# Two-layer transformer trunk with three attention kinds and gated feed-forward layers

A Trainium2 kernel in raw Bass, and a series of changes to it. Each change is traced through the code, then its result is given.

The kernel runs two layers over 512 positions of width 1024, and each layer takes its 16 heads as eight pairs: layer 0 has four "stick" pairs and then four "dil" pairs, and layer 1 has eight "fox" pairs. Operands are split into a high and a low part kept in float32r buffers, so that the products on the tensor engine keep more precision. The function `pieces` makes the four scaled query and key pieces of a pair: a high part, a low part and, for some pieces, a duplicate, counted in `qk_hi_ready`, `qk_lo_ready` and `qk_dup_ready`. The sync engine loads weights, the tensor engine computes products into PSUM, and the scalar, vector and GpSimd engines share the elementwise work. Each engine has its own instruction stream with loops over the pairs, and counted semaphores with thresholds that grow with the pair index j order them.

## The inputs

The reference program's inputs, by name, type and shape:

~~~text
x: float32 [1, 512, 1024]
norm_mix: float32 [2, 1024]
w_qkv_even: float32 [1, 1024, 3072]
w_o_even: float32 [1, 1024, 1024]
w_qkvf_odd: float32 [1, 1024, 3088]
b_forget: float32 [1, 16]
w_o_odd: float32 [1, 1024, 1024]
norm_ffn: float32 [2, 1024]
w_ffn_in: float32 [2, 1024, 5632]
w_ffn_out: float32 [2, 2816, 1024]
norm_final: float32 [1024]
~~~

## The kernel

This version passes the check below. Parts that the changes do not touch are left out, as marked.

~~~python
from contextlib import ExitStack
import numpy as np
import concourse.bass as bass
from concourse import mybir
F32 = mybir.dt.float32
F32R = mybir.dt.float32r
BF16 = mybir.dt.bfloat16
ALU = mybir.AluOpType
ACT = mybir.ActivationFunctionType
AX = mybir.AxisListType.X
P = 128
D, T, DH, DFF, DEPTH = 1024, 512, 64, 2816, 2
NB = D // P
NT = T // P
NF = DFF // P
NPAIR = D // (2 * DH)
HEADS = 2 * NPAIR
STICK = NPAIR // 2
SCALE = DH ** -0.5
EPS = 1e-5
THETA = 500000.0
ROT = DH // 4
CONSTS = 7
MASKED = -1e30
POOL_OUT = 2
JOB = 8 * P
KW = [T - b * P for b in range(NT)]
KO = [sum(KW[:b]) for b in range(NT)]
QW = [(b + 1) * P for b in range(NT)]
QO = [sum(QW[:b]) for b in range(NT)]
TRI = sum(KW)
PACK = {4 * P: (0, 0), 3 * P: (1, 0), P: (1, 3 * P), 2 * P: (2, 0)}
KR, QR = (2, 3, 1, 0), (1, 0, 2, 3)
SIGNALS, DONE, PASSED = 3, (1, 2, 2, 3), (1, 3, 3, 4)
JV, JQK, JO, JIN, NOUT = 8, 2 * NPAIR, NB, 2 * NF, 3
OUT_CHUNKS = [(0, 8), (8, 15), (15, 22)]
JATT = [JV + JQK + JO, JV + 1 + JQK + JO]
FILL = [(range(0, 2),), (range(2, 5), range(5, 7))]
JOB0 = [0, JATT[0] + JIN + NOUT * NB]
SWAP = [(i + ROT // 2) % ROT if i < ROT else i for i in range(32)]
def loop(eng, start, end, body):
    if end - start == 1:
        body(start)
    elif end > start:
        with eng.Fori(start, end) as i:
            body(i)
def blk(i):
    return bass.ds(i, 1)
def trunk(nc, xt_d, gains_d, wa0_d, wa1_d, wf_d, win_d, wout_d, bf_d, rope_d, mult_d, masks_d, out_d):
    ctx = ExitStack()
    with ctx:
        def sb(name, shape, dt=F32):
            return ctx.enter_context(nc.sbuf_tensor(name, shape, dt))
        def bank(name):
            return ctx.enter_context(nc.psum_tensor(name, [P, T], F32))
        def sem(name):
            return ctx.enter_context(nc.semaphore(name))
# ... lines 58 to 63 left out
        f_hi = sb("f_hi", [P, NF * T], F32R)
        f_lo = sb("f_lo", [P, NF * T], F32R)
        used = [0]
        def parts(n, *shape):
            a, used[0] = used[0], used[0] + n
            assert used[0] <= NF * T
            return f_hi[:, a:a + n], f_lo[:, a:a + n]
        o_hi, o_lo = (v.rearrange("p (c t) -> p c t", c=NB) for v in parts(NB * T))
        pt = [parts(TRI) for _ in range(2)]
        sp_hi, sp_lo = parts(TRI)
        st, mv, mv2, st2 = (parts(T) for _ in range(4))
        v_hi, v_lo = (v.rearrange("p (c t) -> p c t", c=NT) for v in parts(NT * P))
        neg_tri, neg_one = parts(P)
        v32 = sb("v32", [P, NT, D])
        s32 = [sb(f"s32_{i}", [P, TRI]) for i in range(2)]
        tmp = sb("tmp", [P, T])
        tmp2 = sb("tmp2", [P, T])
        tmp3 = sb("tmp3", [P, T])
        col_tmp = sb("col_tmp", [P, NT])
        rms = sb("rms", [P, T])
        rms_col = sb("rms_col", [P, NT])
        cosr = sb("cosr", [P, T])
        sinr = sb("sinr", [P, T])
        mult = sb("mult", [P, T])
        ssq = sb("ssq", [P, T])
# ... lines 89 to 100 left out
        f_rows = nc.dram_tensor("f_rows", (2, 4, HEADS, T), F32).ap()
# ... lines 102 to 111 left out
        def zt(e, w):
            b, at = PACK[w]
            return zb[e][b][:, at:at + w]
        x_loaded = [sem(f"x_loaded{i}") for i in range(4)]
        gains_loaded, const_loaded, const_ready, ones_ready = (sem(n) for n in ("gains_loaded", "const_loaded", "const_ready", "ones_ready"))
        w_loaded = [sem("w_loaded0"), sem("w_loaded1")]
        w_hi_ready, w_lo_ready, job_done = sem("w_hi_ready"), sem("w_lo_ready"), sem("job_done")
        h_hi_ready, h_lo_ready, x_new = sem("h_hi_ready"), sem("h_lo_ready"), sem("x_new")
        sq_ready, ssq_ready, ssq_summed, ln_done, rms_ready = (sem(n) for n in ("sq_ready", "ssq_ready", "ssq_summed", "ln_done", "rms_ready"))
        v_ready = sem("v_ready")
        qk_scaled, qk_hi_ready, qk_lo_ready, qk_dup_ready = (sem(n) for n in ("qk_scaled", "qk_hi_ready", "qk_lo_ready", "qk_dup_ready"))
        vs_hi_ready, vs_ready = sem("vs_hi_ready"), sem("vs_ready")
        z_ready, abs_ready, exp_done, ln_ready = (sem(n) for n in ("z_ready", "abs_ready", "exp_done", "ln_ready"))
        sp_ready, sp_hi_ready, sp_lo_ready = sem("sp_ready"), sem("sp_hi_ready"), sem("sp_lo_ready")
        max_ready, rows_exp, rows_mult, rows_inv, rows_ready = (sem(n) for n in ("max_ready", "rows_exp", "rows_mult", "rows_inv", "rows_ready"))
        a_hi_ready, a_lo_ready = sem("a_hi_ready"), sem("a_lo_ready")
        second_ready, stick_exp, pt_hi_ready, pt_lo_ready = (sem(n) for n in ("second_ready", "stick_exp", "pt_hi_ready", "pt_lo_ready"))
        o_summed, o_hi_ready, o_lo_ready = sem("o_summed"), sem("o_hi_ready"), sem("o_lo_ready")
        g_scaled, g_sig, g_silu, u_scaled, act_ready, f_hi_ready, f_lo_ready = (sem(n) for n in (
            "g_scaled", "g_sig", "g_silu", "u_scaled", "act_ready", "f_hi_ready", "f_lo_ready"))
        fg_step, fg_act, rows_stored, rows_loaded = (sem(n) for n in ("fg_step", "fg_act", "rows_stored", "rows_loaded"))
        eps_ready, col_ready, rms_raw, newton = sem("eps_ready"), sem("col_ready"), sem("rms_raw"), sem("newton")
        rows_clear, pool_out_ready = sem("rows_clear"), sem("pool_out_ready")
        rope_shuffled, rope_sin, mv2_clear = sem("rope_shuffled"), sem("rope_sin"), sem("mv2_clear")
        rope_ready, out_ready, out_stored = sem("rope_ready"), sem("out_ready"), sem("out_stored")
        f_gate, f_sig, f_silu, f_up = s32[0][:, 0:T], s32[0][:, T:2 * T], s32[1][:, 0:T], s32[1][:, T:2 * T]
        fg_z, fg_soft, fg_sum, fg_one = (v[0:HEADS, :] for v in (f_gate, f_sig, f_silu, f_up))
        sin_q = ssq[:]
        y32 = v32[:].rearrange("p a b -> p (a b)").rearrange("p (m t) -> p m t", m=NB)
        g_job = JOB0[1]
        def gate_cols(w):
            return w[:, g_job % 2, :].rearrange("p (c n) -> p c n", c=NB)[:, :, 0:HEADS]
        tmp_r = [v[0:HEADS, :] for v in (sp_hi[:, 0:T], sp_hi[:, T:2 * T], sp_lo[:, 0:T], sp_lo[:, T:2 * T], pt[1][0][:, 0:T])]
        block = ctx.enter_context(nc.Block())
        def first_qk_job(L):
            return JOB0[L] + JV + L
        def out_job(L):
            return JOB0[L] + JATT[L] - JO
        def ffn_job(L):
            return JOB0[L] + JATT[L]
        def ffn_out_job(L):
            return ffn_job(L) + JIN
        def own(e):
            return slice(DH * e, DH * (e + 1))
        def other(e):
            return own(1 - e)
        def is_st(kind, i):
            return (i % 2 == 1) == (kind == "stick")
        def pieces(eng, f_hi_part, f_lo_part, f_dup, L, kind, jn, which):
            def tiles(i):
                e = i // 2
                return e, (tmp, tmp2)[i % 2], (st if is_st(kind, i) else mv)[e]
            if f_hi_part:
                for i in which:
                    e, t, to = tiles(i)
                    eng.wait_ge(qk_scaled, jn * 2 + (L * HEADS + 1 + i % 2))
                    if not isinstance(jn, int) or jn > 0:
                        eng.wait_ge(z_ready, jn * (2 * SIGNALS) + (L * HEADS + e - 1) * SIGNALS)
                    f_hi_part(to[own(e), :], t[own(e), :]).then_inc(qk_hi_ready, 1)
            if f_lo_part:
                for i in which:
                    e, t, hi = tiles(i)
                    eng.wait_ge(qk_hi_ready, jn * 4 + (4 * L * NPAIR + i + 1))
                    out = st[e][other(e), :] if is_st(kind, i) else mv2[e][own(e), :]
                    f_lo_part(out, t[own(e), :], hi[own(e), :].bitcast(F32)).then_inc(qk_lo_ready, 1)
            if f_dup:
                for i in which:
                    e, t, hi = tiles(i)
                    if not is_st(kind, i) or kind == "fox":
                        eng.wait_ge(qk_hi_ready, jn * 4 + (4 * L * NPAIR + i + 1))
                        out = st2[e][own(e), :] if is_st(kind, i) else mv[e][other(e), :]
                        f_dup(out, hi[own(e), :].bitcast(F32)).then_inc(qk_dup_ready, 1)
        @block.sync
        def _(sp):
            def load(n0, di, half, src, width=JOB):
                s = n0 % 2
                if n0 >= 2:
                    sp.wait_ge(w_hi_ready, di + (n0 - 1))
                    sp.wait_ge(w_lo_ready, di + (n0 - 1))
                sp.dma_start(w_raw[:, s, 0:width], src).then_inc(w_loaded[s], 16)
            def loads(n0, count, dram, first):
                def two(i):
                    for e in range(2):
                        load(n0 + e, i * 2, i, dram[blk(i * 2 + (first + e))].rearrange("o p n -> p (o n)"))
                loop(sp, 0, count // 2, two)
# ... lines 197 to 206 left out
            def f_load(j):
                for e in range(2):
                    for ab, rows in enumerate((st2[e], mv2[e])):
                        sp.dma_start(rows[DH * (1 - e):DH * (1 - e) + 4, :].bitcast(F32),
                                     f_rows[ab][:, blk(j * 2 + e), :].rearrange("r o t -> r (o t)")).then_inc(rows_loaded, 16)
# ... lines 212 to 233 left out
                    def pair(j):
                        for e in range(2):
                            r = JV + 5 + e
                            load(n + 1 + r, j * 2, j, wa[blk(j * 2 + r)].rearrange("o p n -> p (o n)"))
                        sp.wait_ge(z_ready, j * (2 * SIGNALS) + (HEADS + 2) * SIGNALS)
                        f_load(j + 1)
# ... lines 240 to 245 left out
                def two_tiles(i):
                    for e in range(2):
                        for c, (a, b) in enumerate(OUT_CHUNKS):
                            k = NOUT * e + c
                            load(no + k, i * 6, i * 3,
                                 wout_d[L][blk(i * 2 + e), :, a * P:b * P].rearrange("o p n -> p (o n)"), (b - a) * P)
# ... lines 252 to 260 left out
        def _(pe):
            mm = nc.tensor.matmul
            def job_ready(n0, di):
                pe.wait_ge(w_hi_ready, di + (n0 + 1))
                pe.wait_ge(w_lo_ready, di + (n0 + 1))
            def product(out, s, chunks, hi, lo, start=True, stop=True, wait=None, at=0, ends=True):
                for c, k in enumerate(chunks, at):
                    if wait:
# ... lines 269 to 275 left out
            def h_ready(stage):
                def wait(k):
                    pe.wait_ge(h_hi_ready, stage * NB + k + 1)
                    pe.wait_ge(h_lo_ready, stage * NB + k + 1)
                return wait
            def sum_squares(stage, cols):
                pe.wait_ge(ssq_ready, (stage + 1) * NB)
                last = mm(sums[:], ones[:], ssq[:], start=True, stop=True)
                if cols:
                    for t in range(NT):
                        last = mm(col_sums[:, t:t + 1], ssq[:, t * P:(t + 1) * P], ones[:, 0:1], start=True, stop=True)
                last.then_inc(ssq_summed, 1)
            def read(kind, S):
                if kind == "stick":
                    pe.wait_ge(stick_exp, S * NT + NT)
                else:
                    pe.wait_ge(pt_hi_ready, (S - 2 * STICK) * NT + NT)
                    pe.wait_ge(pt_lo_ready, (S - 2 * STICK) * NT + NT)
            def scores(kind, S, e):
                order = list(range(NT) if kind != "stick" else reversed(range(NT)))
# ... lines 296 to 323 left out
            def transposes(S, e):
                pe.wait_ge(rows_ready, (S - 2 * STICK) * NT + NT)
                for b in range(NT):
                    for k in reversed(range(b + 1)):
# ... lines 328 to 331 left out
            def second(kind, S, e):
                (suffix_sums if kind == "stick" else transposes)(S, e)
            def values(S, kind, e):
                hi, lo = pt[e]
                for n, b in enumerate(KR):
                    X = S if kind == "stick" else S - 2 * STICK
# ... lines 338 to 345 left out
                def wait(k):
                    pe.wait_ge(o_hi_ready, L * HEADS + 2 * k + 2)
                    pe.wait_ge(o_lo_ready, L * HEADS + 2 * k + 2)
# ... lines 349 to 352 left out
            def pair(L, kind, j, before=None, projects=2, first=False, fill=(), ropes=False):
                for e in range(2):
                    S = j * 2 + (L * HEADS + e)
                    pe.wait_ge(qk_lo_ready, j * 4 + (4 * L * NPAIR + 2 * e + 2))
                    pe.wait_ge(qk_dup_ready, j * 4 + (2 * NPAIR + 2 * e + 2) if kind == "fox" else j * 2 + (e + 1))
                    if e == 0 and kind == "fox":
                        pe.wait_ge(rows_loaded, j * 64 + 64)
                    if not first:
                        read(before, S - 2)
                    scores(kind, S, e)
                    if not (first and e == 0):
                        second(before if e == 0 else kind, S - 1, 1 - e)
                    if e < projects:
                        n0 = first_qk_job(L) + 3 + e
                        job_ready(n0, j * 2)
                        if ropes:
                            pe.wait_ge(rope_shuffled, j * 2 + (3 + e - 2 * STICK))
                        else:
                            pe.wait_ge(qk_scaled, j * 2 + (L * HEADS + 3 + e))
                        product(pb[:], n0 % 2, range(NB), h_hi, h_lo)
                    elif fill:
                        if fill[0][0] == 0:
                            pe.wait_ge(qk_scaled, (L + 1) * HEADS)
                        out_part(L, 0, fill[e - projects])
                    if not (first and e == 0):
                        if not first:
                            pe.wait_ge(o_hi_ready, S - 1)
                            pe.wait_ge(o_lo_ready, S - 1)
                        if e == 1:
                            pe.wait_ge(vs_ready, j + (L * NPAIR + 1))
                        values(S - 1, before if e == 0 else kind, 1 - e)
            pe.wait_ge(ones_ready, 1)
            for L in range(DEPTH):
# ... lines 386 to 435 left out
                S = (L + 1) * HEADS
# ... lines 437 to 446 left out
                def added(stage, i, e):
                    pe.wait_ge(x_new, i * 2 + ((stage - 1) * NB + e - 1))
                nj = out_job(L)
                def out_tiles(i):
                    for e in range(2):
                        added(stage + 1, i, e)
                        job_ready(nj + e, i * 2)
                        product(outs[e][:], (nj + e) % 2, range(NB), o_hi, o_lo)
                loop(pe, 1, NB // 2, out_tiles)
                nj = ffn_job(L)
                def in_tiles(i, first=False):
                    for e in range(2):
                        if not first:
                            pe.wait_ge(g_scaled, i * 2 + (L * NF + e - 1))
                        job_ready(nj + 2 * e, i * 4)
                        product(gate[e][:], nj % 2, range(NB), h_hi, h_lo, wait=h_ready(stage + 1) if first and e == 0 else None)
                        if first and e == 0:
                            sum_squares(stage + 1, False)
# ... lines 465 to 473 left out
                def f_ready(k):
                    pe.wait_ge(f_hi_ready, L * NF + k + 1)
                    pe.wait_ge(f_lo_ready, L * NF + k + 1)
                def ffn_tiles(i, first=False):
                    for e in range(2):
                        if not first:
                            added(stage + 2, i, e)
                        for c, (a, b) in enumerate(OUT_CHUNKS):
                            k = NOUT * e + c
                            job_ready(nj + k, i * 6)
                            product(outs[e][:], (nj + k) % 2, range(a, b), fh, fl, c == 0, c == NOUT - 1,
                                    f_ready if first and e == 0 else None)
                ffn_tiles(0, first=True)
                loop(pe, 1, NB // 2, ffn_tiles)
            sum_squares(2 * DEPTH, False)
        @block.scalar
        def _(act):
            f = nc.scalar.activation
            def alone():
                nc.scalar.nop(nofuse=True)
            def split(n0, di=0, half=0, width=JOB, view=None):
                s = n0 % 2
                act.wait_ge(w_loaded[s], half * 16 + 16 * (n0 // 2 + 1))
                if n0 >= 2:
                    act.wait_ge(job_done, di + (n0 - 1))
                view = view or (lambda w: w[:, s, 0:width])
                f(view(w_hi), view(w_raw), ACT.Copy).then_inc(w_hi_ready, 1)
            def squares(stage, m, e, first=False):
                if not first:
                    act.wait_ge(ssq_ready, m + (stage * NB - 1))
                    alone()
                f((tmp, tmp2)[e][:], x[:, m if isinstance(m, slice) else blk(m), :], ACT.Square).then_inc(sq_ready, 1)
            def gained(stage, m, e):
                g = gains[:, stage, blk(m)]
                if stage < 2 * DEPTH:
                    f(h_hi[:, blk(m), :], x[:, blk(m), :], ACT.Copy, scale=g).then_inc(h_hi_ready, 1)
                else:
                    f(y32[:, blk(m), :], x[:, blk(m), :], ACT.Copy, scale=g).then_inc(h_hi_ready, 1)
# ... lines 512 to 520 left out
            def heads_out(S, e, at):
                act.wait_ge(o_summed, S + 1)
                alone()
                r = slice(DH * e, DH * (e + 1))
                f(o_hi[r, at, :], ob[r, :], ACT.Copy).then_inc(o_hi_ready, 1)
            def finish(kind, S, e):
                for n, b in enumerate(KR):
                    act.wait_ge(second_ready, S * SIGNALS + DONE[n])
                    c = slice(KO[b], KO[b] + KW[b])
                    if kind == "stick":
                        f(s32[e][:, c], zt(e, KW[b]), ACT.Exp).then_inc(stick_exp, 1)
                    else:
                        f(pt[e][0][:, c], zt(e, KW[b]), ACT.Copy).then_inc(pt_hi_ready, 1)
            def hi_part(to, x):
                return f(to, x, ACT.Copy)
            def pair(L, kind, j, before=None, splits=True, last=False):
                for e in range(2):
                    S = j * 2 + (L * HEADS + e)
                    buf = s32[e]
                    if before:
                        heads_out(S - 2, e, blk(j - 1))
                    if e == 1:
                        f(v_hi[:], v32[:, :, bass.ds(j * P, P)], ACT.Copy).then_inc(vs_hi_ready, 1)
                    if splits and kind != "stick":
                        split(first_qk_job(L) + 4 + e, j * 2, j)
                    if kind == "stick":
                        for n, b in enumerate(KR):
                            act.wait_ge(z_ready, S * SIGNALS + DONE[n])
                            f(buf[:, KO[b]:KO[b] + KW[b]], zt(e, KW[b]), ACT.Abs).then_inc(abs_ready, 1)
                    if before or e == 1:
                        finish(before if e == 0 else kind, S - 1, 1 - e)
                    if kind != "stick":
                        X = S - 2 * STICK
                        for n, b in enumerate(QR):
                            act.wait_ge(max_ready, X * NT + PASSED[n])
                            sums = {"accum_out": rsum[:, b:b + 1]} if kind == "fox" else {}
                            f(buf[:, QO[b]:QO[b] + QW[b]], zt(e, QW[b]), ACT.Exp,
                              bias=nmax[:, b:b + 1], **sums).then_inc(rows_exp, 1)
                    if splits and kind != "stick" and not (last and e == 1):
                        pieces(act, hi_part, None, None, L, kind, j + 1, range(1, 4) if e else range(1))
                    if splits and kind == "stick":
                        split(first_qk_job(L) + 4 + e, j * 2, j)
                    if kind == "dil":
                        for n, b in enumerate(QR):
                            act.wait_ge(rows_inv, X * NT + (n + 1))
                            c = slice(QO[b], QO[b] + QW[b])
                            f(buf[:, c], buf[:, c], ACT.Copy, scale=rinv[:, b:b + 1]).then_inc(rows_ready, 1)
                    if kind == "stick":
                        for n, b in enumerate(KR):
                            act.wait_ge(abs_ready, S * NT + (n + 1))
                            c = slice(KO[b], KO[b] + KW[b])
                            f(buf[:, c], buf[:, c], ACT.Exp, scale=-1.0).then_inc(exp_done, 1)
                        for n, b in enumerate(KR):
                            act.wait_ge(exp_done, S * NT + (n + 1))
                            c = slice(KO[b], KO[b] + KW[b])
                            f(buf[:, c], buf[:, c], ACT.Ln, bias=1.0).then_inc(ln_ready, 1)
# ... lines 577 to 591 left out
            for L in range(DEPTH):
# ... lines 593 to 619 left out
                        for t in range(NT):
                            f(v32[:, t, 0:T], vb[0][t][:], ACT.Copy, scale=rms_col[:, t:t + 1]).then_inc(v_ready, 1)
                act.wait_ge(job_done, n + JV)
                for t in range(NT):
                    f(v32[:, t, T:D], vb[1][t][:], ACT.Copy, scale=rms_col[:, t:t + 1]).then_inc(v_ready, 1)
                for t in range(1, 4):
                    split(fq + t)
                act.wait_ge(v_ready, (2 * L + 2) * NT)
                if L == 0:
                    pair(0, "stick", 0)
                    loop(act, 1, STICK, lambda j: pair(0, "stick", j, "stick"))
                    pair(0, "dil", STICK, "stick")
                    loop(act, STICK + 1, NPAIR - 2, lambda j: pair(0, "dil", j, "dil"))
                    pair(0, "dil", NPAIR - 2, "dil", last=True)
                    pair(0, "dil", NPAIR - 1, "dil", splits=False)
                else:
                    pair(1, "fox", 0)
                    loop(act, 1, NPAIR - 2, lambda j: pair(1, "fox", j, "fox"))
                    pair(1, "fox", NPAIR - 2, "fox", last=True)
                    pair(1, "fox", NPAIR - 1, "fox", splits=False)
                finish("fox", (L + 1) * HEADS - 1, 1)
                for e in range(2):
                    heads_out((L + 1) * HEADS - 2 + e, e, blk(NPAIR - 1))
                def tail(stage, m, e):
                    act.wait_ge(x_new, m + ((stage - 1) * NB + 1))
                    alone()
                    if stage == 2 * DEPTH:
                        squares(stage, m, e)
                    gained(stage, m, e)
                    if stage < 2 * DEPTH:
                        squares(stage, m, e)
                nj = out_job(L)
                def out_tiles(i):
                    for e in range(2):
                        split(nj + e + 2, i * 2, i)
                        tail(stage + 1, i * 2 + e, e)
                loop(act, 0, NB // 2, out_tiles)
                nj = ffn_job(L)
                def in_tile(i, first=False):
                    if not first:
                        split(nj + 1, i * 2, i)
                    else:
# ... lines 662 to 665 left out
                    f(f_sig, f_gate, ACT.Sigmoid).then_inc(g_sig, 1)
                    if not first:
                        split(nj + 2, i * 2, i)
                    act.wait_ge(act_ready, i + (L * NF + 1))
                    alone()
                    f(f_hi[:].rearrange("p (c t) -> p c t", c=NF)[:, blk(i), :], tmp[:], ACT.Copy).then_inc(f_hi_ready, 1)
                in_tile(0, first=True)
                loop(act, 1, NF, in_tile)
                nj = ffn_out_job(L)
                def ffn_tiles(i, last=False):
                    for e in range(2):
                        for c in range(NOUT):
                            k = NOUT * e + c + 1
                            if last and L == DEPTH - 1 and k == 2 * NOUT:
                                break
                            a, b = OUT_CHUNKS[k % NOUT]
                            if last and k == 2 * NOUT:
                                split(g_job, view=gate_cols)
                            else:
                                split(nj + k, i * 6, i * 3, (b - a) * P)
                        tail(stage + 2, i * 2 + e, e)
                loop(act, 0, NB // 2 - 1, ffn_tiles)
                ffn_tiles(NB // 2 - 1, last=True)
            nc.scalar.preload_act_table_set("natural_log_exp_and_others")
            inverse_rms(2 * DEPTH, False, 3 * DEPTH)
        @block.vector
        def _(dve):
            v = nc.vector
            def split(n0, di=0, width=JOB, view=None):
                s = n0 % 2
                dve.wait_ge(w_hi_ready, di + (n0 + 1))
                view = view or (lambda w: w[:, s, 0:width])
                v.tensor_tensor(view(w_lo), view(w_raw), view(w_hi).bitcast(F32), ALU.subtract).then_inc(w_lo_ready, 1)
            def gained(stage, m):
                dve.wait_ge(h_hi_ready, m + (stage * NB + 1))
                v.scalar_tensor_tensor(h_lo[:, blk(m), :], x[:, blk(m), :], gains[:, stage, blk(m)],
                                       h_hi[:, blk(m), :].bitcast(F32), ALU.mult, ALU.subtract).then_inc(h_lo_ready, 1)
            def refine(stage, cols):
                dve.wait_ge(rms_raw, stage + 1)
                done = [newtons[0]]
                def step(ins):
                    done[0] += 1
                    ins.then_inc(newton, 1)
                    dve.wait_ge(newton, done[0])
                def steps(y, sums, t):
                    step(v.tensor_tensor(t, y, y, ALU.mult))
                    step(v.scalar_tensor_tensor(t, sums, D * EPS, t, ALU.add, ALU.mult))
                    step(v.tensor_scalar(t, t, -0.5 / D, 1.5, ALU.mult, ALU.add))
                    return v.tensor_tensor(y, y, t, ALU.mult)
                if cols:
                    steps(rms_col[:], col_sums[:, 0:NT], col_tmp[:]).then_inc(col_ready, 1)
                steps(rms[:], sums[:], tmp3[:]).then_inc(rms_ready, 1)
                newtons[0] = done[0]
                dve.wait_ge(rms_ready, stage + 1)
            newtons = [0]
            def scaled(L, kind, j, e, src=pb, alone=True):
                dve.wait_ge(job_done, j * 2 + (first_qk_job(L) + e + 1))
                sc, to = ((SCALE, tmp), (1.0, tmp2))[e]
                if kind == "dil":
                    r = (j - STICK) * 2 + e
                    v.scalar_tensor_tensor(to[:], src[:], sc, cosr[:], ALU.mult, ALU.mult)
                    v.stream_shuffle(tmp3[:], src[:], SWAP).then_inc(rope_shuffled, 1)
                    if alone:
                        dve.wait_ge(rope_shuffled, r + 1)
                        v.scalar_tensor_tensor(tmp3[:], tmp3[:], sc, sinr[:], ALU.mult, ALU.mult).then_inc(rope_sin, 1)
                        dve.wait_ge(rope_sin, r + 1)
                        v.tensor_tensor(to[:], to[:], tmp3[:], ALU.add).then_inc(qk_scaled, 1)
                else:
                    v.scalar_tensor_tensor(to[:], src[:], sc, rms[:], ALU.mult, ALU.mult).then_inc(qk_scaled, 1)
            def lo_part(to, x, hi):
                return v.tensor_tensor(to, x, hi, ALU.subtract)
            def heads_out(S, e, at):
                dve.wait_ge(o_hi_ready, S + 1)
                r = slice(DH * e, DH * (e + 1))
                v.tensor_tensor(o_lo[r, at, :], ob[r, :], o_hi[r, at, :].bitcast(F32), ALU.subtract).then_inc(o_lo_ready, 1)
            def finish(kind, S, e):
                for n, b in enumerate(KR):
                    c = slice(KO[b], KO[b] + KW[b])
                    hi, lo = pt[e]
                    if kind == "stick":
                        dve.wait_ge(stick_exp, S * NT + (n + 1))
                        v.tensor_copy(hi[:, c], s32[e][:, c]).then_inc(a_hi_ready, 1)
                    else:
                        dve.wait_ge(pt_hi_ready, (S - 2 * STICK) * NT + PASSED[n])
                        v.tensor_tensor(lo[:, c], zt(e, KW[b]), hi[:, c].bitcast(F32), ALU.subtract).then_inc(pt_lo_ready, 1)
            def pair(L, kind, j, next_kind, before=None, splits=True, last=False):
                for e in range(2):
                    S = j * 2 + (L * HEADS + e)
                    X = S - 2 * STICK
                    buf = s32[e]
                    if next_kind:
                        dve.wait_ge(qk_lo_ready, j * 4 + (4 * L * NPAIR + 4))
                        if next_kind == kind == "dil":
                            dve.wait_ge(qk_scaled, j * 2 + (2 + e))
                        scaled(L, next_kind, j + 1, e, alone=kind == "stick")
                    if before:
                        heads_out(S - 2, e, blk(j - 1))
                    if e == 1:
                        dve.wait_ge(vs_hi_ready, j + (L * NPAIR + 1))
                        v.tensor_tensor(v_lo[:], v32[:, :, bass.ds(j * P, P)], v_hi[:].bitcast(F32), ALU.subtract).then_inc(vs_ready, 1)
                    if last and e == 1:
                        pieces(dve, v.tensor_copy, None, None, L, next_kind, j + 1, range(1, 4))
                    if kind != "stick":
                        for n, b in enumerate(QR):
                            dve.wait_ge(z_ready, S * SIGNALS + DONE[n])
                            v.tensor_reduce(nmax[:, b:b + 1], zt(e, QW[b]), AX, ALU.max, negate=True).then_inc(max_ready, 1)
                    if kind == "stick":
                        pieces(dve, v.tensor_copy, lo_part, v.tensor_copy, L, next_kind, j + 1, range(1, 4) if e else range(1))
                    if before or e == 1:
                        finish(before if e == 0 else kind, S - 1, 1 - e)
                    if kind != "stick" and next_kind:
                        pieces(dve, None, None, v.tensor_copy, L, next_kind, j + 1, range(1, 4) if e else range(1))
                    if splits and kind == "stick":
                        split(first_qk_job(L) + 4 + e, j * 2)
                    if kind == "stick":
                        if before or e == 1:
                            dve.wait_ge(second_ready, S * SIGNALS)
                        def high(n):
                            b = KR[n]
                            dve.wait_ge(sp_ready, S * NT + (n + 1))
                            c = slice(KO[b], KO[b] + KW[b])
                            v.tensor_copy(sp_hi[:, c], buf[:, c]).then_inc(sp_hi_ready, 1)
# ... lines 788 to 794 left out
                    else:
                        def inverse(n):
                            b = QR[n]
                            v.reciprocal(rinv[:, b:b + 1], rsum[:, b:b + 1]).then_inc(rows_inv, 1)
                        def normalised(n):
                            b = QR[n]
                            dve.wait_ge(rows_inv, X * NT + (n + 1))
                            c = slice(QO[b], QO[b] + QW[b])
                            v.tensor_scalar(buf[:, c], buf[:, c], rinv[:, b:b + 1], None, ALU.mult).then_inc(rows_ready, 1)
                        for n, b in enumerate(QR):
                            dve.wait_ge(rows_exp, X * NT + (n + 1))
                            c = slice(QO[b], QO[b] + QW[b])
                            if kind == "dil":
                                v.scalar_tensor_tensor(buf[:, c], buf[:, c], 1.0, mult[:, T - QW[b]:T], ALU.mult, ALU.mult,
                                                       accum_out=rsum[:, b:b + 1]).then_inc(rows_mult, 1)
# ... lines 810 to 812 left out
                            else:
                                inverse(n)
                                if n:
                                    normalised(n - 1)
                        if kind == "dil":
                            dve.wait_ge(rows_mult, X * NT + NT)
                            inverse(NT - 1)
# ... lines 820 to 831 left out
            for L in range(DEPTH):
# ... lines 833 to 835 left out
                if L == 1:
# ... lines 837 to 842 left out
                    dve.wait_ge(fg_step, 1)
                    v.tensor_scalar(fg_z, fg_z, bforget[:], None, ALU.add).then_inc(fg_step, 1)
                    dve.wait_ge(fg_step, 2)
                    v.scalar_tensor_tensor(fg_soft, fg_z, -1.0, fg_z, ALU.mult, ALU.max).then_inc(fg_step, 1)
# ... lines 847 to 855 left out
                for c in range(1 + L, JV):
                    if c != 4:
                        split(n + c + 1)
                    if c == 3:
                        if L == 0:
                            refine(stage, True)
                        split(n + 5)
                    if c == 4 and L == 0:
                        dve.wait_ge(const_loaded, 16 * 5)
                        v.tensor_tensor(cosr[:], cosr[:], rms[:], ALU.mult).then_inc(rope_ready, 1)
                        v.tensor_tensor(sinr[:], sinr[:], rms[:], ALU.mult).then_inc(rope_ready, 1)
                        dve.wait_ge(rope_ready, 2)
                        v.tensor_scalar(sin_q, sinr[:], SCALE, None, ALU.mult).then_inc(rope_ready, 1)
                kind = ("stick", "fox")[L]
                split(fq + 1)
                scaled(L, kind, 0, 0, src=first_tiles[0])
                split(fq + 2)
                scaled(L, kind, 0, 1, src=first_tiles[1])
                pieces(dve, v.tensor_copy, lo_part, v.tensor_copy, L, kind, 0, range(4))
                split(fq + 3)
                if L == 0:
                    pair(0, "stick", 0, "stick")
                    loop(dve, 1, STICK - 1, lambda j: pair(0, "stick", j, "stick", "stick"))
                    pair(0, "stick", STICK - 1, "dil", "stick")
                    pair(0, "dil", STICK, "dil", "stick")
                    loop(dve, STICK + 1, NPAIR - 2, lambda j: pair(0, "dil", j, "dil", "dil"))
                    pair(0, "dil", NPAIR - 2, "dil", "dil", last=True)
                    pair(0, "dil", NPAIR - 1, None, "dil", splits=False)
                else:
                    pair(1, "fox", 0, "fox")
                    loop(dve, 1, NPAIR - 2, lambda j: pair(1, "fox", j, "fox", "fox"))
                    pair(1, "fox", NPAIR - 2, "fox", "fox", last=True)
                    pair(1, "fox", NPAIR - 1, None, "fox", splits=False)
                finish("fox", (L + 1) * HEADS - 1, 1)
                for e in range(2):
                    heads_out((L + 1) * HEADS - 2 + e, e, blk(NPAIR - 1))
                def tail(stage, m, e, done, di, between=None):
                    dve.wait_ge(job_done, di + (done + 1))
                    v.tensor_tensor(x[:, blk(m), :], x[:, blk(m), :], outs[e][:], ALU.add).then_inc(x_new, 1)
                    if between:
                        between()
                    if stage < 2 * DEPTH:
                        gained(stage, m)
                nj = out_job(L)
                def out_tiles(i, first=False):
                    for e in range(2):
                        if first and e == 0:
                            dve.wait_ge(w_lo_ready, nj + 2)
                        tail(stage + 1, i * 2 + e, e, nj + e, i * 2, lambda: split(nj + e + 2, i * 2))
                out_tiles(0, first=True)
                loop(dve, 1, NB // 2, out_tiles)
                nj = ffn_job(L)
                def in_tile(i, e, first=False):
                    t = i + L * NF
                    if not first:
                        split(nj + 1, i * 2)
                    else:
# ... lines 913 to 915 left out
                    v.tensor_tensor(f_gate, gate[e][:], rms[:], ALU.mult).then_inc(g_scaled, 1)
                    if not first:
                        split(nj + 2, i * 2)
                    dve.wait_ge(g_sig, t + 1)
# ... lines 920 to 922 left out
                    dve.wait_ge(u_scaled, t + 1)
                    if not (first and L == 0):
                        dve.wait_ge(f_lo_ready, t)
                    v.tensor_tensor(tmp[:], f_silu, f_up, ALU.mult).then_inc(act_ready, 1)
# ... lines 927 to 932 left out
                def in_tiles(i):
                    for e in range(2):
                        in_tile(i * 2 + e, e)
                loop(dve, 1, NF // 2, in_tiles)
                nj = ffn_out_job(L)
                def ffn_tiles(i, last=False):
# ... lines 939 to 955 left out
        def _(pool):
# ... lines 957 to 967 left out
            def stage_squares(stage):
                def two(i, first=False):
                    for e in range(2):
                        squares(stage, i * 2 + e, e, first and e == 0)
                two(0, first=True)
                loop(pool, 1, NB // 2, two)
            def low(S, e, ready, hi, lo, done):
                for n, b in enumerate(KR):
                    pool.wait_ge(ready, S * NT + (n + 1))
                    c = slice(KO[b], KO[b] + KW[b])
                    g.tensor_tensor(lo[:, c], s32[e][:, c], hi[:, c].bitcast(F32), ALU.subtract).then_inc(done, 1)
            def weights(S, e):
                low(S, e, a_hi_ready, *pt[e], a_lo_ready)
            def stick_pair(j, first=False):
                for e in range(2):
                    S = j * 2 + e
                    if not (first and e == 0):
                        weights(S - 1, 1 - e)
                    low(S, e, sp_hi_ready, sp_hi, sp_lo, sp_lo_ready)
            def lo_part(to, x, hi):
                return g.tensor_tensor(to, x, hi, ALU.subtract)
            def softmax_pair(L, kind, j, finish=False):
                for e in range(2):
                    if kind == "dil":
                        r = (j - STICK) * 2 + (2 + e)
                        pool.wait_ge(rope_shuffled, r + 1)
                        g.tensor_tensor(tmp3[:], tmp3[:], (sin_q, sinr[:])[e], ALU.mult).then_inc(rope_sin, 1)
                        pool.wait_ge(rope_sin, r + 1)
                        to = (tmp, tmp2)[e]
                        g.tensor_tensor(to[:], to[:], tmp3[:], ALU.add).then_inc(qk_scaled, 1)
                        pool.wait_ge(qk_scaled, j * 2 + (3 + e))
                    n0 = first_qk_job(L) + 4 + e
# ... lines 1000 to 1004 left out
                    if finish and e == 0:
                        weights(2 * STICK - 1, 1)
                        pool.wait_ge(a_lo_ready, 2 * STICK * NT)
                    for i in (range(1, 4) if e else range(1)):
                        if i:
# ... lines 1010 to 1055 left out
def _tiles(w):
    k, n = w.shape
    return w.reshape(k // P, P, n // P, P).transpose(2, 1, 0, 3).reshape(n // P, P, k)
def _attention_jobs(w, w_o):
    q, k, v = w[:, 0:D], w[:, D:2 * D], w[:, 2 * D:3 * D]
    vj = v.reshape(4, 2, P, 2, T).transpose(3, 0, 2, 1, 4).reshape(JV, P, JOB)
    qk = np.stack([_tiles(q), _tiles(k)], 1).reshape(JQK, P, JOB)
    return np.ascontiguousarray(np.concatenate([vj, qk, _tiles(w_o)], 0))
def kernel(x, norm_mix, w_qkv_even, w_o_even, w_qkvf_odd, b_forget, w_o_odd, norm_ffn, w_ffn_in, w_ffn_out, norm_final):
# ... lines 1065 to 1082 left out
    for name, v in arrays.items():
        v = np.ascontiguousarray(v)
        feed[f"in_{name}"] = v
        args.append(nc.dram_tensor(f"in_{name}", v.shape, mybir.dt.from_np(v.dtype), kind="ExternalInput").ap())
    args.append(nc.dram_tensor("out_t", (P, NB, T), F32, kind="ExternalOutput").ap())
# ... lines 1088 to 1092 left out
~~~

## The check

Each version is built for the chip and then run in the instruction-level simulator with its race detector on. The run must end, and the outputs must be finite and agree with the reference within bounds. A version can fail by a data race (a PSUM bank conflict among them), a semaphore race, a deadlock, NaN or inf, wrong values, a read of memory that it has not written, or a refusal by the build. The simulator fills memory that was never written with NaN and refuses most reads of bytes that still belong to an earlier tile.

## Change 1, to the kernel above

~~~diff
--- before.py
+++ after.py
@@ -878,8 +878,7 @@
                     loop(dve, 1, STICK - 1, lambda j: pair(0, "stick", j, "stick", "stick"))
                     pair(0, "stick", STICK - 1, "dil", "stick")
                     pair(0, "dil", STICK, "dil", "stick")
-                    loop(dve, STICK + 1, NPAIR - 2, lambda j: pair(0, "dil", j, "dil", "dil"))
-                    pair(0, "dil", NPAIR - 2, "dil", "dil", last=True)
+                    loop(dve, STICK + 1, NPAIR - 1, lambda j: pair(0, "dil", j, "dil", "dil"))
                     pair(0, "dil", NPAIR - 1, None, "dil", splits=False)
                 else:
                     pair(1, "fox", 0, "fox")
~~~

The vector engine's layer-0 "dil" pair at NPAIR - 2 moves into the preceding loop and is no longer traced with last=True, while the scalar engine's calls stay as they are. Two things are to be checked: whether the waits in the looped vector pair reach the right counts at j = NPAIR - 2, and whether pieces 1 to 3 of pair NPAIR - 1 each get one qk_hi_ready increment.

The thresholds in the vector engine's `pair` are expressions in j. At j = 6 in layer 0, `dve.wait_ge(qk_lo_ready, j * 4 + (4 * L * NPAIR + 4))` asks for 28, the four low pieces of each of pairs 0 to 6, and S is 12 and 13. A loop index gives the same numbers as an integer, so this place holds.

Pairs 0 to 6 bring `qk_hi_ready` to 28. For pair 7 the scalar call still has `last=True`, so `not (last and e == 1)` passes only piece 0: 29. Pieces 1 to 3 belonged to the vector block under `if last and e == 1:`, which layer 0 now does not trace.

At e = 1 the vector engine's duplicate of piece 1 waits for 7 * 4 + 2 = 30. Its reciprocals for S = 13 stand behind that wait. The scalar engine waits on `rows_inv` for 5 * 4 + 1 = 21 with 20 counted. Its pair 7 has `splits=False`, and its next high pieces, in layer 1, stand behind that wait. The two engines hold each other.

Verdict: it deadlocks.

Result: the version deadlocked.

~~~text
DeadlockException: Deadlock detected!
simulate(): machine quiescent with 11 timeline(s) still parked — deadlock:
  Core 0: ACT waits for DVE, DVE waits for ACT.
  The program has branches, so an instruction said to be still to come may never run.
  Core 0: ACT is stuck at I-4939 (Activation, kernel.py:567): rows_inv (Sem138) is 20 and must be >= 21. DVE I-6510 (Reciprocal, kernel.py:798) adds 1 on each pass of its loop, and DVE is stuck in that loop at I-6583; 47 more instructions would add to it.
  Core 0: DVE is stuck at I-6583 (TensorCopy, kernel.py:183): qk_hi_ready (Sem123) is 29 and must be >= 30. ACT I-5343 (Activation, kernel.py:535) would add 1, but comes 193 instructions after I-4939, where ACT is stuck; 15 more instructions would add to it.
[cut]
~~~

## Change 2, to the kernel above

~~~diff
--- before.py
+++ after.py
@@ -533,7 +533,7 @@
                         f(pt[e][0][:, c], zt(e, KW[b]), ACT.Copy).then_inc(pt_hi_ready, 1)
             def hi_part(to, x):
                 return f(to, x, ACT.Copy)
-            def pair(L, kind, j, before=None, splits=True, last=False):
+            def pair(L, kind, j, before=None, splits=True):
                 for e in range(2):
                     S = j * 2 + (L * HEADS + e)
                     buf = s32[e]
@@ -556,7 +556,7 @@
                             sums = {"accum_out": rsum[:, b:b + 1]} if kind == "fox" else {}
                             f(buf[:, QO[b]:QO[b] + QW[b]], zt(e, QW[b]), ACT.Exp,
                               bias=nmax[:, b:b + 1], **sums).then_inc(rows_exp, 1)
-                    if splits and kind != "stick" and not (last and e == 1):
+                    if splits and kind != "stick":
                         pieces(act, hi_part, None, None, L, kind, j + 1, range(1, 4) if e else range(1))
                     if splits and kind == "stick":
                         split(first_qk_job(L) + 4 + e, j * 2, j)
@@ -629,13 +629,11 @@
                     pair(0, "stick", 0)
                     loop(act, 1, STICK, lambda j: pair(0, "stick", j, "stick"))
                     pair(0, "dil", STICK, "stick")
-                    loop(act, STICK + 1, NPAIR - 2, lambda j: pair(0, "dil", j, "dil"))
-                    pair(0, "dil", NPAIR - 2, "dil", last=True)
+                    loop(act, STICK + 1, NPAIR - 1, lambda j: pair(0, "dil", j, "dil"))
                     pair(0, "dil", NPAIR - 1, "dil", splits=False)
                 else:
                     pair(1, "fox", 0)
-                    loop(act, 1, NPAIR - 2, lambda j: pair(1, "fox", j, "fox"))
-                    pair(1, "fox", NPAIR - 2, "fox", last=True)
+                    loop(act, 1, NPAIR - 1, lambda j: pair(1, "fox", j, "fox"))
                     pair(1, "fox", NPAIR - 1, "fox", splits=False)
                 finish("fox", (L + 1) * HEADS - 1, 1)
                 for e in range(2):
@@ -748,7 +746,7 @@
                     else:
                         dve.wait_ge(pt_hi_ready, (S - 2 * STICK) * NT + PASSED[n])
                         v.tensor_tensor(lo[:, c], zt(e, KW[b]), hi[:, c].bitcast(F32), ALU.subtract).then_inc(pt_lo_ready, 1)
-            def pair(L, kind, j, next_kind, before=None, splits=True, last=False):
+            def pair(L, kind, j, next_kind, before=None, splits=True):
                 for e in range(2):
                     S = j * 2 + (L * HEADS + e)
                     X = S - 2 * STICK
@@ -763,8 +761,6 @@
                     if e == 1:
                         dve.wait_ge(vs_hi_ready, j + (L * NPAIR + 1))
                         v.tensor_tensor(v_lo[:], v32[:, :, bass.ds(j * P, P)], v_hi[:].bitcast(F32), ALU.subtract).then_inc(vs_ready, 1)
-                    if last and e == 1:
-                        pieces(dve, v.tensor_copy, None, None, L, next_kind, j + 1, range(1, 4))
                     if kind != "stick":
                         for n, b in enumerate(QR):
                             dve.wait_ge(z_ready, S * SIGNALS + DONE[n])
@@ -878,13 +874,11 @@
                     loop(dve, 1, STICK - 1, lambda j: pair(0, "stick", j, "stick", "stick"))
                     pair(0, "stick", STICK - 1, "dil", "stick")
                     pair(0, "dil", STICK, "dil", "stick")
-                    loop(dve, STICK + 1, NPAIR - 2, lambda j: pair(0, "dil", j, "dil", "dil"))
-                    pair(0, "dil", NPAIR - 2, "dil", "dil", last=True)
+                    loop(dve, STICK + 1, NPAIR - 1, lambda j: pair(0, "dil", j, "dil", "dil"))
                     pair(0, "dil", NPAIR - 1, None, "dil", splits=False)
                 else:
                     pair(1, "fox", 0, "fox")
-                    loop(dve, 1, NPAIR - 2, lambda j: pair(1, "fox", j, "fox", "fox"))
-                    pair(1, "fox", NPAIR - 2, "fox", "fox", last=True)
+                    loop(dve, 1, NPAIR - 1, lambda j: pair(1, "fox", j, "fox", "fox"))
                     pair(1, "fox", NPAIR - 1, None, "fox", splits=False)
                 finish("fox", (L + 1) * HEADS - 1, 1)
                 for e in range(2):
~~~

The last parameter is removed from both pair functions, the NPAIR - 2 pairs join their loops, and the scalar engine issues the high pieces that the vector engine issued there. Two things are to be checked: whether each piece of pair NPAIR - 1 is written and counted in qk_hi_ready exactly once, and whether the scalar engine's later place for those pieces leaves no cycle of waits through max_ready and qk_scaled.

The scalar guard now reads `if splits and kind != "stick":`, and its layer-0 loop covers j = 5 and 6. At j = 6 it issues piece 0 for e = 0 and `range(1, 4)` for e = 1, while the vector engine's call in a softmax pair passes None for the high part. Layer 0 counts 4 for pair 0, 16 from the stick pairs and 12 from j = 4 to 6, which is 32. Layer 1 counts 4 + 7 * 4 = 32. Each piece is written and counted once.

At j = 6, e = 1 the scalar engine first needs `max_ready` up to 24. The vector engine issues those reductions before its duplicates wait for `qk_hi_ready` at 30 and 32. The pieces then need `qk_scaled` at 16. GpSimd's add supplies it once `rope_shuffled` is 8, and `scaled` shuffles before the reductions. GpSimd's e = 0 pass takes piece 0 only. In layer 1 `scaled` counts `qk_scaled` itself, at the same place. `z_ready` at 42 was already required by the last reduction. None of these waits leads back to these pieces.

Verdict: it passes the check.

Result: the version passed the check.

## Change 3, to the kernel above

~~~diff
--- before.py
+++ after.py
@@ -763,8 +763,6 @@
                     if e == 1:
                         dve.wait_ge(vs_hi_ready, j + (L * NPAIR + 1))
                         v.tensor_tensor(v_lo[:], v32[:, :, bass.ds(j * P, P)], v_hi[:].bitcast(F32), ALU.subtract).then_inc(vs_ready, 1)
-                    if last and e == 1:
-                        pieces(dve, v.tensor_copy, None, None, L, next_kind, j + 1, range(1, 4))
                     if kind != "stick":
                         for n, b in enumerate(QR):
                             dve.wait_ge(z_ready, S * SIGNALS + DONE[n])
~~~

The vector engine's pair function loses the block that issued the high pieces 1 to 3 of pair j + 1 when last is set and e is 1. Two things are to be checked: whether the qk_hi_ready waits for pair NPAIR - 1 all reach their counts, and whether st and mv hold that pair's high parts before scores reads them.

Both engines' calls at NPAIR - 2 still pass `last=True`. On the scalar engine `not (last and e == 1)` therefore leaves out pieces 1 to 3 of pair 7, and the vector block that issued them is deleted. Pairs 0 to 6 give `qk_hi_ready` 28 and piece 0 gives 29. At j = 6, e = 1 the vector engine's duplicate of piece 1 waits for 7 * 4 + 2 = 30.

The Trainium skill's TensorE page calls the scalar and vector queues strict FIFO. The reciprocals for S = 13 thus stay behind that wait, and the scalar engine stops at `act.wait_ge(rows_inv, X * NT + (n + 1))`, which needs 21 and has 20. Its next high pieces, in layer 1, lie behind this. The circle is closed.

Pieces 1 to 3 would go to `mv[0]`, `st[1]` and `mv[1]`. Before `scores` at pair 7 the tensor engine waits for `qk_dup_ready` at 15. Seven pairs gave 14, and the next is the stopped copy, so the old contents are not read. Layer 1 has the same gap, but layer 0 comes first.

Verdict: it deadlocks.

Result: the version deadlocked.

~~~text
DeadlockException: Deadlock detected!
simulate(): machine quiescent with 22 timeline(s) still parked — deadlock:
  core 0 I-1775: parked on SemWait { wait: SyncWait { sync_type: semaphore, id: 124, ant_name: Some("qk_lo_ready"), wait_mode: sem_ge_imm, wait_value: Some(30), wait_reg: None }, receive_overhead_ns: 12 }
  core 0 I-4939: parked on SemWait { wait: SyncWait { sync_type: semaphore, id: 138, ant_name: Some("rows_inv"), wait_mode: sem_ge_imm, wait_value: Some(21), wait_reg: None }, receive_overhead_ns: 8 }
  core 0 I-4941: parked on DeviceAcquire { device: Engine { engine: Activation, component: WAIT_STAGE }, role: OTHER, parts: DeviceParts { mask: 65535, mode: 0 } }
  core 0 I-4943: parked on DeviceAcquire { device: Engine { engine: Activation, component: WAIT_STAGE }, role: OTHER, parts: DeviceParts { mask: 65535, mode: 0 } }
[cut]
~~~
